# A change to a kernel

A Trainium2 kernel in raw Bass. Each change is traced through the code before it is run; then its result is given, and at the end why.

## The inputs

From the reference program:

~~~python
D_MODEL = 1024
BATCH = 1
SEQ = 512
DEPTH = 1
HEAD_DIM = 64
N_HEADS_A = 4
N_HEADS_C = 4
N_HEADS_D = 4
CONV_CH = 4 * HEAD_DIM
CONV_K = 3
MIX_WIDTH = (N_HEADS_A + N_HEADS_C + N_HEADS_D) * HEAD_DIM + CONV_CH
N_GROUPS = MIX_WIDTH // HEAD_DIM
BLOCK = 128
CMP_LEN = 32
CMP_STRIDE = 16
CMP_HIDDEN = 256
SEL_BLOCK = 64
N_SELECT = 16
NSA_WINDOW = 512
N_NSA_BRANCH = 3
DILATED_CONFIGS = ((128, 1), (512, 4), (2048, 16))
D_FF = -(-(8 * D_MODEL) // (3 * 256)) * 256
A_COLS = N_HEADS_A * HEAD_DIM + 6 * HEAD_DIM + N_NSA_BRANCH * N_HEADS_A
IN_COLS = A_COLS + 3 * CONV_CH + 3 * N_HEADS_C * HEAD_DIM + 3 * N_HEADS_D * HEAD_DIM
NEG_INF = -1e30
FORCE_SCORE = 1e6
RMS_EPS = 1e-6
D_SSM = 512
SSM_GROUP = 16
N_SSM_GROUPS = D_SSM // SSM_GROUP
SSM_STATE = 64
D_ATTN = D_MODEL - D_SSM
N_Q_HEADS = D_ATTN // HEAD_DIM
N_KV_HEADS = 2
Q_PER_KV = N_Q_HEADS // N_KV_HEADS
KV_DIM = N_KV_HEADS * HEAD_DIM
D_IN = D_SSM + D_ATTN + 2 * KV_DIM
WINDOW = 128
N_BUCKETS = 32
def setup_inputs(seed=0):
    out = dict(first_inputs(seed))
    for name, value in second_inputs(seed + 1).items():
        if name != "x":
            out[name + "_2"] = value
    return out
def setup_inputs(seed=0):
    import zlib
    import numpy as np
    out = dict(_drawn_inputs(seed))
    spreads = {}
    factors = {'b_gate': 2.833,
     'g_q_nsa': 8.0,
     'g_k_cmp': 8.0,
     'g_k_slc': 8.0,
     'g_k_win': 8.0,
     'pe_k_cmp': 6.826,
     'g_q_dil': 8.0,
     'g_k_dil': 7.6,
     'g_out': 3.765,
     'g_ffn': 5.037,
     'b_mod_2': 2.922,
     'norm1_w_2': 6.017,
     'lam_re_2': 64.0,
     'lam_im_2': 46.488,
     'log_dt_2': 55.248,
     'ssm_b_re_2': 64.0,
     'ssm_b_im_2': 64.0,
     'ssm_c_re_2': 64.0,
     'ssm_c_im_2': 59.232,
     'b_glu_2': 64.0,
     'q_norm_w_2': 8.0,
     'k_norm_w_2': 8.0,
     'sinks_2': 188.538,
     'out_norm_ssm_2': 63.76,
     'out_norm_attn_2': 63.328,
     'norm2_w_2': 16.169,
     'conv_b_2': 30.72,
     'rel_bias_2': 8.0}
    for name, (base, spread) in spreads.items():
        noise = np.random.default_rng([zlib.crc32(name.encode()), seed]).standard_normal(out[name].shape)
        drawn = base * np.exp(spread * noise) if base else spread * noise
        out[name] = jnp.asarray(drawn.astype(out[name].dtype))
    for name, factor in factors.items():
        out[name] = (out[name] * factor).astype(out[name].dtype)
    return out
~~~

## The kernel

This version passes the check below. Parts that the changes do not touch are left out, as marked.

~~~python
from contextlib import ExitStack
import numpy as np
import concourse.bass as bass
from concourse import mybir
F = mybir.dt.float32
R = mybir.dt.float32r
ACT = mybir.ActivationFunctionType
ALU = mybir.AluOpType
AX = mybir.AxisListType
P = 128
S = 512
D = 1024
KT = D // P
# ... lines 14 to 22 left out
TS = 4
# ... lines 24 to 47 left out
KEPT, NKEPT = layout([("ident", P), ("ind", 8 * 16)])
# ... lines 49 to 73 left out
def round_chunk(act, k, slot, loaded, used, width=CW):
# ... lines 75 to 77 left out
    act.activation(k.whi[:, slot, 0:width], k.raw[:, slot, 0:width], ACT.Copy).then_inc(k.w_hi, 1)
# ... lines 79 to 95 left out
        mm = split_mm(pe, banks[t], hi[:, j, cols], lo[:, j, cols], xhi[:, j, :], xlo[:, j, :], j == 0, j == KT - 1)
# ... lines 97 to 106 left out
class Norm:
    def __init__(self, k, name, acc, root, bank, squares=None):
        self.acc, self.root, self.bank = acc, root, bank
        self.sq = k.sq if squares is None else squares
        self.squared, self.added, self.summed, self.rooted, self.inverted, self.rounded, self.split = (
            k.sem(f"{name}_{what}") for what in
            ("squared", "added", "summed", "rooted", "inverted", "rounded", "split"))
    def act_square(self, act, k, src, j, scale=1.0):
        if j >= 4:
            act.wait_ge(self.added, max(1, j - 4))
        act.activation(self.sq[:, j % 4, :], src, ACT.Square, scale=scale).then_inc(self.squared, 1)
    def add(self, eng, k, j):
        eng.wait_ge(self.squared, j + 1)
        if j == 1:
            ins = eng.tensor_tensor(self.acc[:, :], self.sq[:, 0, :], self.sq[:, 1, :], ALU.add)
        else:
            eng.wait_ge(self.added, j - 1)
            ins = eng.tensor_tensor(self.acc[:, :], self.acc[:, :], self.sq[:, j % 4, :], ALU.add)
        ins.then_inc(self.added, 1)
    def pe_sum(self, pe, k, added, tail):
        pe.wait_ge(self.added, added)
        mm = pe.matmul(self.bank[:, :], k.ones[:, :], self.acc[:, :], start=True, stop=not tail)
        for j in tail:
            pe.wait_ge(self.squared, j + 1)
            mm = pe.matmul(self.bank[:, :], k.ones[:, :], self.sq[:, j % 4, :], start=False, stop=j == tail[-1])
        mm.then_inc(self.summed, 1)
    def act_root(self, act, n, eps_col):
        act.wait_ge(self.summed, 1)
        act.activation(self.root[:, :], self.bank[:, :], ACT.Ln, bias=eps_col, scale=1.0 / (P * n))\
            .then_inc(self.rooted, 1)
        act.wait_ge(self.rooted, 1)
        act.activation(self.root[:, :], self.root[:, :], ACT.Exp, scale=-0.5).then_inc(self.inverted, 1)
def plain_round(act, norm, hi, src, gain):
    act.activation(hi, src, ACT.Copy, scale=gain).then_inc(norm.rounded, 1)
# ... lines 141 to 144 left out
def shifted_dve(dve, k, scaled, rounded, split, x, gain, shift, xhi, xlo):
    def scale(j):
        if j >= 4:
            dve.wait_ge(split, j - 3)
        dve.scalar_tensor_tensor(out=k.sq[:, j % 4, :], in0=x[:, j, :], scalar=gain(j), in1=k.root[:, :],
# ... lines 150 to 161 left out
class FeedForward:
# ... lines 163 to 200 left out
        k, n, bank = self.k, self.down_chunk(half, j), self.k.bank[4 + j % 2]
# ... lines 202 to 212 left out
    def act_up(self, act, i):
# ... lines 214 to 219 left out
        act.activation(self.hhi[:, i % HALF, :], up, ACT.Copy).then_inc(self.rounded, 1)
    def dve_up(self, dve, i, root, between):
# ... lines 222 to 225 left out
        dve.tensor_tensor(gate, k.bank[a][:, :], root, ALU.mult).then_inc(self.gated, 1)
        dve.tensor_tensor(up, k.bank[a + 1][:, :], root, ALU.mult).then_inc(self.freed, 1)
# ... lines 228 to 243 left out
    def act_up_conv(self, act, i, taps, bias):
# ... lines 245 to 254 left out
        act.activation(self.hhi[:, i % HALF, :], k.sq[:, val, :], ACT.Copy).then_inc(self.rounded, 1)
# ... lines 256 to 287 left out
class Modulation:
# ... lines 289 to 348 left out
    def pe_after(self, pe, turn):
# ... lines 350 to 354 left out
        if turn == self.summed_at + 1:
            pe.wait_ge(self.copied, 1)
            for t in range(3):
                mm = pe.transpose(self.k.bank[7][:, P * t:P * t + P], self.acc[:, 0, P * t:P * t + P], self.k.ident)
# ... lines 359 to 377 left out
def attention(k, name, units, branches, sbank, tbank, obank, place):
# ... lines 379 to 386 left out
    def pe_step(pe, g, between=None):
# ... lines 388 to 392 left out
        def turn(u):
# ... lines 394 to 397 left out
            for b in range(len(unit.blocks)):
                mm = pe.transpose(tbank[u % nt][:, P * b:P * b + P], k.prob[:, u % 4, P * b:P * b + P], k.ident)
# ... lines 400 to 453 left out
    def act_step(act, g):
# ... lines 455 to 459 left out
        def move(u):
# ... lines 461 to 466 left out
            act.activation(place(b % 2, unit), tbank[u % nt][:, 0:w].rearrange("p (b q) -> p b q", q=P),
                           ACT.Copy).then_inc(moved, 1)
        def store_pair(p):
            act.wait_ge(summed, p + 1)
            act.activation(branches[2 * p].out, obank[branches[2 * p].group // 2 % no][:, :], ACT.Copy)\
# ... lines 472 to 484 left out
def program(nc, io):
    root_ctx = ExitStack()
    with root_ctx:
# ... lines 488 to 494 left out
        def sb(name, shape, dt=F, ctx=root_ctx):
            return ctx.enter_context(nc.sbuf_tensor(name, shape, dt))
        k.bank = [root_ctx.enter_context(nc.psum_tensor(f"bank{i}", [P, 512], F)) for i in range(8)]
# ... lines 498 to 516 left out
        k.ident = kept[:, KEPT["ident"][0]:KEPT["ident"][1]]
# ... lines 518 to 561 left out
        k.root = sb("root", [P, S], ctx=front_ctx)
# ... lines 563 to 592 left out
        r1 = Norm(k, "r1", x_sum, k.root, k.bank[7])
# ... lines 594 to 656 left out
        with nc.Block() as block:
# ... lines 658 to 687 left out
            def _(act):
# ... lines 689 to 700 left out
                def values_out(to, n, i0, i1):
                    w = in_width(n) // KT
                    for i in range(i0, i1):
                        last = act.activation(to[:, i, :], in_bank(n, i // 2)[:, 256 * (i % 2):256 * (i % 2) + w], ACT.Copy,
                                              scale=r_col[:, i:i + 1])
                    last.then_inc(stored_t, 1)
                for n in range(4):
# ... lines 708 to 710 left out
                    act.activation(k.whi[:, 0, part], k.raw[:, 0, part], ACT.Copy).then_inc(first_hi if n < 3 else k.w_hi, 1)
# ... lines 712 to 722 left out
                act.activation(r_col[:, 0:4], k.bank[7][:, 0:4], ACT.Copy).then_inc(r_set, 1)
# ... lines 724 to 728 left out
                act.activation(hid_parts[:, :], k.bank[7][:, 0:256], ACT.Copy).then_inc(c_copied, 1)
# ... lines 730 to 754 left out
                act.activation(v_cmp[:, :], k.bank[6][0:NCMP, 64:128], ACT.Copy).then_inc(c_root, 1)
# ... lines 756 to 759 left out
                for g in range(att.steps):
# ... lines 761 to 766 left out
                    if 10 <= g < 14:
                        h = g - 10
                        act.wait_ge(t_c, h + 1)
                        act.activation(pcT[:, h, :], k.bank[7][0:NCMP, :], ACT.Copy).then_inc(m_c, 1)
# ... lines 771 to 778 left out
            def _(dve):
# ... lines 780 to 787 left out
                def features_out(n, t):
                    dve.wait_ge(*((tile_made, halves_made(n)) if t == 0 else (k.w_used, n + 1)))
                    tile = 2 * IN[n][1] + t
                    if tile in (T_QC, T_QC + 1):
                        ins = dve.scalar_tensor_tensor(out=proj[:, tile, :], in0=in_bank(n, t)[:, :], scalar=0.125,
                                                       in1=k.root[:, :], op0=ALU.mult, op1=ALU.mult)
                    else:
                        ins = dve.tensor_tensor(proj[:, tile, :], in_bank(n, t)[:, :], k.root[:, :], ALU.mult)
# ... lines 796 to 869 left out
                i0 = KEPT["ident"][0]
# ... lines 871 to 939 left out
            def _(pe):
# ... lines 941 to 950 left out
                def feature_chunk(n):
                    pe.wait_ge(k.w_lo, n + 1)
                    for t in range(2):
# ... lines 954 to 958 left out
                        if n == 1 and t == 0:
                            r1.pe_sum(pe, k, KT - 2, [KT - 1])
# ... lines 961 to 1002 left out
                for i in range(NT):
                    mm = pe.matmul(k.bank[7][:, i:i + 1], k.root[0:1, P * i:P * i + P], k.ones[0:1, 0:1], start=True,
# ... lines 1005 to 1071 left out
                for g in range(att.steps):
# ... lines 1073 to 1086 left out
                    if 9 <= g < 13:
# ... lines 1088 to 1091 left out
                        for i in range(NT):
                            mm = pe.transpose(k.bank[7][0:NCMP, P * i:P * i + P], pc[:, h, i, :], k.ident)
# ... lines 1094 to 1113 left out
            return slice(P if u else 0, S)
        def stick_bank(h, u):
            return k.bank[3 * (h % 2) + u]
        IN2_AT = (0, 1, 4, 2, 3)
        OUT, GU, IN2 = 12, 16, 16 + 2 * (HALF + KT)
        gone(proj_ctx)
        mid_ctx = ExitStack()
        k.sq = sb("squares", [P, 4, S], ctx=mid_ctx)
        k.root = sb("rms_root", [P, S], ctx=mid_ctx)
        square_sum = sb("square_sum", [P, S], ctx=mid_ctx)
        ssm_ctx = ExitStack()
        powers_at = here()
        powers = sb("b_powers", [P, TS, 2, 4, P], ctx=ssm_ctx)
        cols = sb("ssm_cols", [P, 21, 16], ctx=ssm_ctx)
        round_cols = sb("round_cols", [P, 2], ctx=ssm_ctx)
        twist_at = (nc.sbuf_base + 31) // 32 * 32
        twist = sb("ssm_products", [P, 2, S], ctx=ssm_ctx)
        ffn_ctx = ExitStack()
        rows_at = here()
        a_rows = sb("a_rows", [P, 2, S], ctx=ffn_ctx)
        xhi = nc.alloc_sbuf_tensor_at("xhi_ffn1", [P, KT, S], R, offset=o_at)
        circle_at = here()
        xlo = sb("xlo_ffn1", [P, KT, S], R, ffn_ctx)
        lift_at = here()
        modulation = Modulation(k, io, sb, ffn_ctx, pr, mods)
        time_at = here()
# ... lines 1140 to 1146 stand in the diff
                                          "rounded", "split", "added"))
        def stick_out(p):
            return k.bank[2] if p else k.bank[7]
        late_bank = k.bank[5]
        def wide_of(e):
            return k.bank[6 + e % 2] if e < 6 else k.bank[e - 3]
        def out_bank(t):
            return (k.bank[0], k.bank[1]) if t % 2 == 0 else (k.bank[6], k.bank[7])
        shift1, scale1, gate1, shift2, scale2, gate2 = (mods[:, 8 * n:8 * n + 8] for n in range(6))
        g_ffn = pr("g_ffn")
        b_in, col_exp, col_sin, col_den, col_inv, a_made, a_turned, a_moved, cols_made, powered, c_in, lifted, b_out = (
            k.sem(f"ssm_{w}") for w in ("b_in", "exponents", "sines", "denominator", "inverse", "wide", "turned", "rows",
                                        "cols_made", "powers", "c_in", "c_lifted", "b_out"))
        b_scratch = nc.dram_tensor("b_scratch", (2, P, 2 * TS, 2 * P), F, kind="Internal").ap()
        u_scratch = nc.dram_tensor("u_scratch", (2, 2, P, S), F, kind="Internal").ap()
        BESIDE_POWERS, BESIDE_LIFTS = (19, 20, 21), (26, 27, 28, 29)
        POWERS, LIFTS = 6 * (TS - 1), 6 * (TS + 1)
        time_in, time_set, turned, angled, sined, half_sined, circled = (
            k.sem(f"circle_{w}") for w in ("time_in", "time_set", "turns", "angles", "sines", "half_sines", "cosines"))
        time = over("time", [P, S], time_at)
        angles = over("angles", [P, 4, S], o_at)
        half_sines = over("half_sines", [P, 2, S], o_at + 4 * TILE)
        circle = over("cos_sin", [P, 16, 2, NCK], circle_at)
        lift = over("c_lifted", [P, 2, 16, TS + 1, 32], lift_at)
        ssm_c = over("ssm_c", [P, 2, 16, 32], rows_at)
        chunk_time = time[:, :].rearrange("p (c t) -> p c t", t=TS)[:, :, 0]
        clock = k.bank[6][:, 0:NCK]
        border_hi, border_lo = k.sem("border_first_hi"), k.sem("border_first_lo")
        def border_round(act, half, sem):
# ... lines 1176 to 1179 left out
            act.activation(k.whi[:, (IN2 + 1) % 2, part], k.raw[:, (IN2 + 1) % 2, part], ACT.Copy).then_inc(sem, 1)
        def border_rest(dve, half, hi_sem, hi, lo_sem):
            part = slice(CW // 2 * half, CW // 2 * half + CW // 2)
            dve.wait_ge(hi_sem, hi)
            dve.tensor_tensor(k.wlo[:, (IN2 + 1) % 2, part], k.raw[:, (IN2 + 1) % 2, part],
                              k.whi[:, (IN2 + 1) % 2, part].bitcast(F), ALU.subtract).then_inc(lo_sem, 1)
# ... lines 1186 to 1192 left out
        def _(sp):
# ... lines 1194 to 1197 left out
            sp.dma_start(powers[:, 0, :, :, :], io["ssm_b"].rearrange("p (a t n) -> p a t n", a=2, t=4))\
                .then_inc(b_in, 16)
            sp.dma_start(time[:, :], io["time"]).then_inc(time_in, 16)
            for n in range(GU, IN2 + 3):
# ... lines 1202 to 1205 left out
                if GU + 24 <= n < GU + 32:
# ... lines 1207 to 1209 left out
                    sp.dma_start(b_scratch[pair, rows, :, :],
                                 powers[rows, :, :, 2 * pair:2 * pair + 2, :]
# ... lines 1212 to 1216 left out
        def _(pool):
# ... lines 1218 to 1246 left out
            for j in range(1, KT - 1):
                r2.add(pool, k, j)
# ... lines 1249 to 1270 left out
            for j in range(1, KT - 1):
                r3.add(pool, k, j)
            own.pool = chain.n
        @block.scalar
        def _(act):
# ... lines 1276 to 1295 left out
            def stick_store(p):
                act.wait_ge(st_out, p + 1)
                act.activation(o_all[:, 4 + p, :], stick_out(p)[:, :], ACT.Copy).then_inc(st_stored, 1)
# ... lines 1299 to 1320 left out
            for e, j in enumerate(LATE):
                act.wait_ge(gn_scaled, 7 + e)
                act.activation(ghi[:, j, :], o_all[:, j, :], ACT.Copy).then_inc(gn_hi, 1)
            own.act = chain.n
            act.activation(col(DT), pr("log_dt"), ACT.Exp).then_inc(col_exp, 1)
            for t in range(4):
                n = OUT + t + 2
                round_chunk(act, k, n % 2, 16 * (n // 2 + 1), n - 1)
                for j in (2 * t, 2 * t + 1):
                    act.wait_ge(added1, j + 1)
                    plain_round(act, r2, xhi[:, j, :], x[:, j, :], g_ffn[:, j:j + 1])
                for j in (2 * t, 2 * t + 1):
                    r2.act_square(act, k, x[:, j, :], j)
# ... lines 1334 to 1341 left out
            r2.act_root(act, KT, eps_col[:, 0:1])
# ... lines 1343 to 1351 left out
            def sines(b):
                ang, half_sine = angles[:, b, :], half_sines[:, b % 2, :]
                act.wait_ge(angled, b + 1)
# ... lines 1355 to 1360 left out
            for half in range(2):
                for i in range(HALF * half, HALF * half + HALF):
                    ffn.act_up(act, i)
                    if half == 0 and i in (6, 8):
                        act.wait_ge(a_turned, i // 2 - 2)
                        act.activation(a_rows[:, i // 2 - 3, :], k.bank[6][:, :], ACT.Copy).then_inc(a_moved, 1)
                for j in range(KT):
                    if half == 0 or j < KT - 1:
                        ffn.act_weights(act, ffn.down_chunk(half, j) + 2)
                    if half == 1:
                        act.wait_ge(ffn.added, KT + j + 1)
                        r3.act_square(act, k, x[:, j, :], j)
# ... lines 1373 to 1383 left out
            border_round(act, 0, border_hi)
            r3.act_root(act, KT, eps_col[:, 0:1])
            own.act = chain.n
        @block.vector
        def _(dve):
# ... lines 1389 to 1471 left out
            for t in range(4):
# ... lines 1473 to 1477 left out
                for j in (2 * t, 2 * t + 1):
                    plain_rest(dve, r2, j, xlo[:, j, :], x[:, j, :], g_ffn[:, j:j + 1], xhi[:, j, :])
            dve.wait_ge(col_den, 3)
            dve.reciprocal(col(DEN), col(DEN)).then_inc(col_inv, 1)
            dve.wait_ge(r2.inverted, 1)
            def angle(b):
# ... lines 1484 to 1492 left out
                dve.tensor_scalar(ang, ang, 0.5, -0.5, ALU.min, ALU.max).then_inc(angled, 1)
# ... lines 1494 to 1502 left out
            def make_powers(e0, count):
                for e in range(e0, min(e0 + count, POWERS)):
# ... lines 1505 to 1511 left out
                    was, now = (powers[:, m, :, :, :].rearrange("p a t n -> p a (t n)") for m in (n - 1, n))
# ... lines 1513 to 1541 left out
                else:
                    modulation.multiply(dve, 4 - part)
            modulation.set_picks(dve)
            turn = 0
            for half in range(2):
                for i in range(HALF * half, HALF * half + HALF):
                    ffn.dve_up(dve, i, k.root[:, :], lambda part: beside(turn, part))
                    modulation.dve_after(dve, chain, turn)
                    turn += 1
                for j in range(KT):
                    ffn.dve_down(dve, x, half, j)
                    if half == 0 or j < KT - 1:
                        ffn.dve_weights(dve, ffn.down_chunk(half, j) + 2)
                    modulation.multiply(dve, modulation.PLAN[turn])
                    if half == 1:
                        if j == 0:
                            make_lifts(7 * len(BESIDE_LIFTS), LIFTS)
                        if j == 1:
                            dve.wait_ge(time_in, 16)
                            dve.wait_ge(a_moved, 2)
                            dve.tensor_copy(clock, chunk_time).then_inc(time_set, 1)
                            dve.wait_ge(time_set, 1)
                        if 1 <= j < 5:
                            angle(j - 1)
                        if 3 <= j < 7:
                            cosine(j - 3)
# ... lines 1568 to 1574 stand in the diff
                for h in heads:
                    if h >= 2:
                        pe.wait_ge(st_exp, UNITS * (h - 1))
                for kt in range(NT):
                    u, lo, hi = piece(kt)
                    for h in heads:
                        mm = pe.matmul(stick_bank(h, u)[:, lo:hi], head(T_KC, h)[:, P * kt:P * kt + P],
                                       head(T_QC, h)[:, P * kt:S], start=(kt < 3), stop=True,
                                       skip_group_check=(kt == 3))
                        if kt != 2:
                            mm.then_inc(st_z[h % 2], 1)
            def add(out, weights, moving):
                return pe.matmul(out, weights, moving, start=False, stop=True, skip_group_check=True)
            def rest(h):
                kept = [keep[:, h % 2, u, :] for u in range(UNITS)]
                banks = [stick_bank(h, u) for u in range(UNITS)]
                sums = later_sums[:, h % 2, :]
                pe.wait_ge(st_keep, UNITS * h + UNITS)
                add(banks[0][:, 0:S], c("negtri"), kept[0][:, 0:S])
                add(banks[0][:, P:2 * P], neg_ones[:, :], kept[1][:, P:2 * P])
                pe.wait_ge(st_later, 2 * h + 2)
                add(banks[0][:, 2 * P:S], neg_ones[:, :], sums[:, 0:2 * P]).then_inc(st_rest, 1)
                add(banks[1][:, P:S], c("negtri"), kept[1][:, P:S])
                add(banks[1][:, 2 * P:3 * P], neg_ones[:, :], kept[2][:, 2 * P:3 * P])
                add(banks[1][:, 3 * P:S], neg_ones[:, :], sums[:, 2 * P:3 * P]).then_inc(st_rest, 1)
                add(banks[2][:, P:S], c("negtri"), kept[2][:, P:S])
# ... lines 1601 to 1662 left out
            for e, m in enumerate(LATE):
                wide(6 + e, m)
            out_part(1, (1, 2))
            out_part(0, (4, 5)).then_inc(k.w_used, 1)
            out_part(1, (3, 6, 7, 4, 5)).then_inc(k.w_used, 1)
            for t in (2, 3):
                pe.wait_ge(k.w_lo, OUT + t + 1)
                pe.wait_ge(added1, 2 * t - 2)
                out_part(t, (0, 1, 2, 3, 6, 7, 4, 5)).then_inc(k.w_used, 1)
            turn = 0
            for half in range(2):
                for i in range(HALF * half, HALF * half + HALF):
                    ffn.pe_up(pe, i, r2.split if i == 0 else None)
                    if i == 0:
                        r2.pe_sum(pe, k, KT - 2, [KT - 1])
                    if half == 0 and i in (5, 7):
                        a = i // 2 - 2
                        pe.wait_ge(a_made, a + 1)
                        if a == 1:
                            pe.wait_ge(a_moved, 1)
                        for t in range(4):
                            mm = pe.transpose(k.bank[6][:, P * t:P * t + P], twist[:, a, P * t:P * t + P], k.ident)
                        mm.then_inc(a_turned, 1)
                    modulation.pe_after(pe, turn)
                    turn += 1
                for j in range(KT):
# ... lines 1689 to 1696 stand in the diff
        GLU, OUT2 = IN2 + 5, IN2 + 6
        mix_ctx = ExitStack()
        bt = sb("b_turned", [P, 2, S], ctx=mix_ctx)
        sb("cos_sin_room", [P, 16, 2, NCK], ctx=mix_ctx)
        sb("c_lifted_room", [P, 2, 16, TS + 1, 32], ctx=mix_ctx)
        proj2_at = here()
        proj2 = sb("proj2", [P, 9, S], ctx=mix_ctx)
        v2_at = here()
        v2 = sb("v2", [P, NT, P], ctx=mix_ctx)
        y = o_all
        bias_at = here()
        bias2 = sb("bias2", [P, 8, 257], ctx=mix_ctx)
        kx2_at = here()
        kx2 = sb("kx2", [P, S], ctx=mix_ctx)
        v_wide = over("values_by_feature", [P, S], kx2_at)
        k.nmax = sb("nmax2", [P, 32], ctx=mix_ctx)
        k.rsum = sb("rsum2", [P, 32], ctx=mix_ctx)
        xhi = over("xhi_in2", [P, KT, S], o_at, R)
        xlo_at = here()
        xlo = sb("xlo_in2", [P, KT, S], R, mix_ctx)
        hot = over("hot", [33, 384], twist_at)
        rel_rows = over("rel_rows", [P, 384], kx2_at)
        rel = over("rel", [33, 8], v2_at)
        rel_wide = over("rel_wide", [33, 8, 16], v2_at + 32)
        prob2 = over("prob2", [P, 6, 260], xlo_at)
        probT2 = over("probT2", [P, 2, 256 * NT], xlo_at + 6240)
        square_b = over("square_b", [P, S], xlo_at + 4160)
        lag = over("lag_weights", [P, 4, TS, P], twist_at)
        b_rows = [over("b_rows0", [P, 4, 2, 2, P], bias_at), over("b_rows1", [P, 4, 2, 2, P], proj2_at + 4 * TILE)]
        u_rows = powers[:, 1:3, :, :, :].rearrange("p n a t c -> p (n a) t c")
        states = [powers[:, part, :, :, :].rearrange("p n a t c -> p n (a t) c") for part in (slice(0, 4, 3), slice(1, 3))]
        spin_tmp = k.sq[:, :, :].rearrange("p (a s) (t c) -> p a (s t) c", a=2, c=NCK)
        back_tmp = k.sq[:, :, :].rearrange("p n (t c) -> p n t c", c=NCK)
        root_a, root_b = k.root, square_sum
# ... lines 1731 to 1742 left out
        evac2a, evac2v, half_made, bt_made, bt_sb, values_sb, values_turned = (
# ... lines 1744 to 1751 left out
        (v_made, v_turned, v_summed, v_scanned, s_parts, s_made, lag_sum, lag_zero,
         lag_set, lag_skip, y_made, y_sum) = (k.sem(f"ssm_{w}") for w in (
             "inputs", "turned_in", "summed", "scanned", "parts", "states",
             "lag_sums", "lag_zeros", "lag_weights", "lag_skips",
# ... lines 1756 to 1774 left out
        def head_squares2(m):
            return (square_sum, proj2[:, 6, :], proj2[:, 7, :], square_sum, square_b)[m]
# ... lines 1777 to 1784 left out
        def _(sp):
# ... lines 1786 to 1798 left out
                for m in range(TS):
                    sp.dma_start(u_rows[rows_of(m), 2 * pair:2 * pair + 2, :, :].rearrange("p b q c -> p (b q) c"),
                                 across[TS - 1 - m]).then_inc(u_rows_in[pair], 16)
            sp.wait_ge(b_out, 128)
            for pair in range(2):
                powers_of = b_scratch[pair].rearrange("(q r) (m a) c -> m r q (a c)", q=4, a=2)
                for m in range(TS):
                    sp.dma_start(b_rows[pair][rows_of(m), :, :, :, :].rearrange("p q a b n -> p q (a b n)"),
                                 powers_of[m]).then_inc(b_rows_in[pair], 16)
            load_chunk(sp, k, (IN2 + 3) % 2, io["w_in2"][IN2_AT[3]], after_lo=IN2 + 2)
            turn_inputs(0)
            sp.wait_ge(rel_sb, 1)
            sp.dma_start(io["rel_scratch"].rearrange("h (a b) j -> (h a) b j", b=8),
                         rel_rows[:, :].unsqueeze(1).broadcast_to([P, 8, 384])).then_inc(rel_out, 16)
            load_chunk(sp, k, (IN2 + 4) % 2, io["w_in2"][IN2_AT[4]], after_lo=IN2 + 3)
            turn_inputs(1)
            sp.wait_ge(rel_out, 16)
            sp.wait_ge(v_made, 1)
            sp.dma_start(bias2[:, :, 0:256], bass.AP(io["rel_scratch"].tensor, io["rel_scratch"].offset + P - 1,
                                                     [[383, P], [P * 384, 8], [1, 256]])).then_inc(rel_in, 16)
            load_chunk(sp, k, GLU % 2, io["w_glu"], after_lo=GLU - 1)
            for c in range(3):
                load_chunk(sp, k, (OUT2 + c) % 2, io["w_out2"][c], after_lo=OUT2 + c - 1)
            sp.wait_ge(rel_in, 16)
        @block.gpsimd
        def _(pool):
            pool.wait_ge(h3_rounded, KT)
            pool.wait_ge(h3_split, KT)
            pool.wait_ge(hot_in, 32)
            pool.wait_ge(lag_sum, 1)
            nc.clear_and_free_semaphores(feed_sems)
            pool.memset(lag[:, :, :, :], 0.0).then_inc(lag_zero, 1)
        r5 = Norm(k, "r5", square_sum, root_attn, k.bank[7])
        r4 = Norm(k, "r4", sum_b, root_ssm, k.bank[6], ssm_squares)
        sm_gelu, sm_zhi, sm_zlo, sm_made, sm_sig, sm_done = (
            k.sem(f"glu_{w}") for w in ("gelu", "z_rounded", "z_split", "made", "tanh", "done"))
        @block.scalar
        def _(act):
            chain = act_chain(act)
            def next_weights(n):
                act.wait_ge(k.w_loaded[n % 2], 16 * (n // 2 + 1))
                act.wait_ge(k.w_used, n - 1)
                act.activation(k.whi[:, n % 2, :], k.raw[:, n % 2, :], ACT.Copy).then_inc(k.w_hi, 1)
            def first_tile(n, tile, bank):
                if n > IN2:
                    act.wait_ge(half_made, n - IN2)
                if tile < 4:
                    act.activation(by_step(proj2[:, tile, :]), by_chunk(bank[:, :]), ACT.Copy).then_inc(evac2a, 1)
                else:
                    act.activation(proj2[:, tile, :], bank[:, :], ACT.Copy).then_inc(evac2a, 1)
            def square(m):
                act.activation(head_squares2(m)[:, :] if m in (0, 3, 4) else head_squares2(m), proj2[:, HEADS2[m], :],
                               ACT.Square).then_inc(h2_sq, 1)
            def exps(p):
                act.wait_ge(l_maxed, p + 1)
                for r in range(2):
                    i, h, at, _ = local(p, r)
                    s, u = 2 * (p % 3) + r, 2 * p + r
                    act.activation(prob2[:, s, at:257], prob2[:, s, at:257], ACT.Exp, bias=k.nmax[:, u:u + 1],
                                   accum_out=k.rsum[:, u:u + 1]).then_inc(l_exped, 1)
            def move(p):
# ... lines 1860 to 1864 left out
                act.activation(probT2[:, :, at:at + w],
                               turn_bank[p % 2][:, :].rearrange("p (r q) -> p r q", r=2)[:, :, 0:w],
                               ACT.Copy).then_inc(l_moved, 1)
            def output(b):
                act.wait_ge(y_made, b + 1)
                act.activation(by_chunk(y[:, b, :]), by_step(y_bank[:, :]), ACT.Copy).then_inc(y_sum, 1)
            def attn_round(g):
                act.wait_ge(l_stored, g + 1)
                plain_round(act, r5, ahi[:, g, :], y[:, 4 + g, :], o_attn[:, g:g + 1])
                r5.act_square(act, k, y[:, 4 + g, :], g)
            def gate_tanh(t):
                act.wait_ge(sm_made, t + 1)
                act.activation(tanhs[:, t, :], k.bank[6][:, :], ACT.Tanh, bias=b_half[:, t:t + 1], scale=0.5)\
                    .then_inc(sm_sig, 1)
            def ssm_round(t):
                act.wait_ge(sm_done, t + 1)
                plain_round(act, r4, shi[:, t, :], y[:, t, :], o_half[:, t:t + 1])
            def store(g):
                act.wait_ge(l_summed, g + 1)
                act.activation(y[:, 4 + g, :], o_bank[:, :], ACT.Copy).then_inc(l_stored, 1)
            for j in range(KT):
                act.wait_ge(h3_scaled, j + 1)
                act.activation(xhi[:, j, :], k.sq[:, j % 4, :], ACT.Identity, bias=shift1[:, j:j + 1])\
                    .then_inc(h3_rounded, 1)
                if j == 3:
                    border_round(act, 1, k.w_hi)
            act.wait_ge(hot_in, 32)
            act.activation(rel_wide[:, :, :], rel[:, :].unsqueeze(2).broadcast_to([33, 8, 16]), ACT.Copy)\
                .then_inc(rel_spread, 1)
            act.wait_ge(k.w_used, IN2 + 1)
            first_tile(IN2, 0, k.bank[0])
# ... lines 1896 to 1904 stand in the diff
            act.wait_ge(lag_sum, 1)
            act.wait_ge(lag_zero, 1)
            for q in range(4):
                r = slice(32 * q, 32 * q + 32)
                act.activation(lag[r, :, :, 32 * q:32 * q + 32],
                               y_bank[r, :].rearrange("p (b d n) -> p b d n", b=4, d=TS), ACT.Copy).then_inc(lag_set, 1)
            act.wait_ge(evac2a, 3)
            square(0)
            act.wait_ge(k.w_used, IN2 + 3)
            act.wait_ge(rel_out, 16)
            act.activation(v_wide[:, :], k.bank[1][:, :], ACT.Copy).then_inc(values_sb, 1)
            next_weights(IN2 + 4)
            first_tile(IN2 + 3, 4, k.bank[0])
            act.wait_ge(evac2a, 4)
            square(1)
            act.wait_ge(evac2v, 4)
            square(2)
            act.wait_ge(h2_sum, 3)
            act.activation(root_a[0:96, :], k.bank[7][0:96, :], ACT.Ln, bias=eps_col[0:96, 0:1],
                           scale=1.0 / HD).then_inc(h2_root, 1)
            act.wait_ge(h2_root, 1)
            act.activation(root_a[0:96, :], root_a[0:96, :], ACT.Exp, scale=-0.5).then_inc(h2_inv, 1)
            next_weights(GLU)
            first_tile(IN2 + 4, 6, k.bank[0])
            act.wait_ge(evac2a, 5)
            square(3)
            act.wait_ge(k.w_used, IN2 + 5)
            act.activation(proj2[:, 7, :], k.bank[1][:, :], ACT.Copy).then_inc(evac2a, 1)
            act.wait_ge(evac2a, 6)
            square(4)
            for p in range(PAIRS + 1):
# ... lines 1936 to 1957 left out
                if p in (GELU_AT + 1, GELU_AT + 2):
                    for t in (0, 1) if p == GELU_AT + 1 else (2, 3):
                        act.wait_ge(sm_gelu, t + 1)
                        act.activation(zhi[:, t, :], y[:, t, :], ACT.Copy).then_inc(sm_zhi, 1)
# ... lines 1962 to 1979 left out
        def _(dve):
# ... lines 1981 to 1991 left out
            def spin(pair, qs):
                st = states[pair]
                dve.wait_ge(v_made, pair + 1)
# ... lines 1995 to 2035 left out
            def skips():
                dve.wait_ge(lag_set, 4)
                for b in range(4):
                    dve.scalar_tensor_tensor(out=lag[:, b, 0, :], in0=k.ident, scalar=pr("d_skip")[:, b:b + 1],
# ... lines 2040 to 2048 left out
                dve.wait_ge(sm_sig, t + 1)
                dve.scalar_tensor_tensor(out=y[:, t, :], in0=tanhs[:, t, :], scalar=1.0, in1=y[:, t, :], op0=ALU.add,
                                         op1=ALU.mult).then_inc(sm_done, 1)
            def attn_rest(g):
                plain_rest(dve, r5, g, alo[:, g, :], y[:, 4 + g, :], o_attn[:, g:g + 1], ahi[:, g, :])
            def ssm_rest(t):
                plain_rest(dve, r4, t, slo[:, t, :], y[:, t, :], o_half[:, t:t + 1], shi[:, t, :])
            def bias(p):
                if p >= 3:
                    dve.wait_ge(l_turned, p - 2)
                for r in range(2):
                    i, h, at, _ = local(p, r)
                    s, u = 2 * (p % 3) + r, 2 * p + r
                    dve.wait_ge(l_scored, u + 1)
                    dve.tensor_tensor_reduce(prob2[:, s, at:257], score_bank[p % 2][r][:, at:257],
                                             bias2[:, h, at:257], 1.0, NEG, ALU.add, ALU.max,
                                             k.nmax[:, u:u + 1]).then_inc(l_biased, 1)
                dve.wait_ge(l_biased, 2 * p + 2)
                dve.tensor_scalar(k.nmax[:, 2 * p:2 * p + 2], k.nmax[:, 2 * p:2 * p + 2], -1.0, None,
                                  ALU.mult).then_inc(l_maxed, 1)
            def normalise(p):
                dve.wait_ge(l_exped, 2 * p + 2)
                dve.reciprocal(k.rsum[:, 2 * p:2 * p + 2], k.rsum[:, 2 * p:2 * p + 2]).then_inc(l_inverted, 1)
                dve.wait_ge(l_inverted, p + 1)
                for r in range(2):
                    _, _, at, _ = local(p, r)
# ... lines 2075 to 2080 stand in the diff
            dve.wait_ge(border_lo, 1)
            border_rest(dve, 1, k.w_hi, IN2 + 2, k.w_lo)
            chain.link(dve.tensor_scalar(g_heads2[:, 0:4], g_heads2[:, 0:4], HD ** -0.5, None, ALU.mult))
            chain.link(dve.tensor_scalar(b_half, b_half, 0.5, None, ALU.mult))
            chain.link(dve.tensor_scalar(o_half, o_half, 0.5, None, ALU.mult))
            second_tile(IN2, 1)
            next_rest(IN2 + 2)
            spin(0, (0, 1))
            second_tile(IN2 + 1, 3)
            spin(0, (2, 3))
            spin_sums(0)
            next_rest(IN2 + 3)
            scan(0)
            next_rest(IN2 + 4)
            skips()
            spin(1, range(4))
            spin_sums(1)
            for b in (4, 5):
                dve.memset(k.bank[b][:, 256:257], 0.0).then_inc(l_zero, 1)
            dve.wait_ge(values_turned, 1)
            dve.tensor_copy(v2[:, :, :], k.bank[7][:, :].rearrange("p (i n) -> p i n", n=P)).then_inc(evac2v, 1)
            second_tile(IN2 + 3, 5)
            scan(1)
            for part in range(6):
                spin_back(0, part)
            for part in range(3):
# ... lines 2107 to 2151 left out
        def _(pe):
            def features(n, t, js=range(KT)):
                hi = k.whi[:, n % 2, :].rearrange("p (k n) -> p k n", n=256)
                lo = k.wlo[:, n % 2, :].rearrange("p (k n) -> p k n", n=256)
                cols = slice(P * t, P * t + P)
                for j in js:
                    mm = split_mm(pe, k.bank[t][:, :], hi[:, j, cols], lo[:, j, cols], xhi[:, j, :], xlo[:, j, :],
                                  j == 0, j == KT - 1)
                return mm
            def inputs(pair):
                pe.wait_ge(b_rows_in[pair], 16 * TS)
                pe.wait_ge(u_rows_in[pair], 16 * TS)
                for b in range(2):
                    for a in range(2):
                        for q in range(4):
                            at = NCK * (2 * b + a)
                            mm = pe.matmul(in_banks[q][:, at:at + NCK], b_rows[pair][:, q, a, b, :],
                                           u_rows[:, 2 * pair + b, q, :], start=True, stop=True)
                mm.then_inc(v_made, 1)
            def sums2(m, n):
                pe.wait_ge(h2_sq, m + 1)
                sq = head_squares2(m)
                row = m if m < 3 else m - 3
                group_sums(pe, k.bank[7], row, n, sq[:, :] if m in (0, 3, 4) else sq).then_inc(h2_sum, 1)
            def wide2(m):
                pe.wait_ge(h2_inv, 1 if m < 3 else 2)
                if m >= 2:
                    pe.wait_ge(h2_scaled, m)
# ... lines 2180 to 2185 stand in the diff
                    for a in range(2):
                        mm = pe.matmul(y_bank[r, at:at + 32 * TS], bt[:, a, 32 * i:32 * i + 32],
                                       lift[:, a, i, 0:TS, :].rearrange("p d n -> p (d n)"), start=(a == 0),
                                       stop=(a == 1))
                mm.then_inc(lag_sum, 1)
            def lags(b):
                pe.wait_ge(lag_skip, b + 1)
                if b:
                    pe.wait_ge(y_sum, b)
                for d in range(TS):
                    pe.matmul(y_bank[:, NCK * d:S], lag[:, b, d, :], proj2[:, b, 0:S - NCK * d], start=(d == 0),
                              stop=True, skip_group_check=d > 0)
            def from_states(b):
                pe.wait_ge(s_made, 2 * b + 2)
                for t in range(TS):
                    for a in range(2):
                        for q in range(4):
                            r = slice(32 * q, 32 * q + 32)
                            mm = pe.matmul(y_bank[r, NCK * t + 1:NCK * t + NCK], lift[:, a, 4 * b + q, t + 1, :],
                                           states[b // 2][:, a, 4 * (b % 2) + q, 0:NCK - 1], start=False, stop=True,
                                           skip_group_check=True)
                mm.then_inc(y_made, 1)
            def scores(p):
                if p >= 2:
                    pe.wait_ge(l_biased, 2 * p - 2)
                for r in range(2):
# ... lines 2212 to 2216 left out
            def turn(p):
# ... lines 2218 to 2220 left out
                for r in range(2):
                    _, _, at, blocks = local(p, r)
                    for b in range(len(blocks)):
                        mm = pe.transpose(turn_bank[p % 2][:, 256 * r + P * b:256 * r + P * b + P],
                                          prob2[:, 2 * (p % 3) + r, at + P * b:at + P * b + P], k.ident)
                mm.then_inc(l_turned, 1)
            def values(g):
                pe.wait_ge(l_moved, NT * g + NT)
                if g:
                    pe.wait_ge(l_stored, g)
                kv = g // 2
                for kt in range(NT):
                    w = min(S - P * kt, 256)
                    for r in range(2):
                        mm = pe.matmul(o_bank[HD * r:HD * r + HD, P * kt:P * kt + w], v2[:, kt, HD * kv:HD * kv + HD],
                                       probT2[:, r, 256 * kt:256 * kt + w], start=(kt == 0), stop=True,
                                       skip_group_check=kt > 0)
                mm.then_inc(l_summed, 1)
            def glu(t):
                if t == 0:
                    pe.wait_ge(k.w_lo, GLU + 1)
                    pe.wait_ge(sm_zlo, 4)
                else:
                    pe.wait_ge(sm_sig, t)
                hi = k.whi[:, GLU % 2, :].rearrange("p (k n) -> p k n", n=S)
                lo = k.wlo[:, GLU % 2, :].rearrange("p (k n) -> p k n", n=S)
                for j in range(4):
                    mm = split_mm(pe, k.bank[6][:, :], hi[:, j, P * t:P * t + P], lo[:, j, P * t:P * t + P],
                                  zhi[:, j, :], zlo[:, j, :], j == 0, j == 3)
                mm.then_inc(sm_made, 1)
# ... lines 2251 to 2276 stand in the diff
            pe.wait_ge(evac2v, 2)
            features(IN2 + 2, 1).then_inc(k.w_used, 1)
            pe.wait_ge(v_turned, 4)
            inputs(1)
            pe.wait_ge(k.w_lo, IN2 + 4)
            pe.wait_ge(evac2a, 3)
            features(IN2 + 3, 0).then_inc(half_made, 1)
            pe.wait_ge(values_sb, 1)
            for i in range(NT):
                mm = pe.transpose(k.bank[7][:, P * i:P * i + P], v_wide[:, P * i:P * i + P], k.ident)
            mm.then_inc(values_turned, 1)
            features(IN2 + 3, 1).then_inc(k.w_used, 1)
            pe.wait_ge(k.w_lo, IN2 + 5)
            pe.wait_ge(evac2a, 4)
            features(IN2 + 4, 0, range(4))
            pe.wait_ge(evac2v, 4)
            for m in range(3):
                sums2(m, 3)
            features(IN2 + 4, 0, range(4, KT)).then_inc(half_made, 1)
            features(IN2 + 4, 1, range(6))
            pe.wait_ge(v_turned, 8)
            wide2(0)
            wide2(1)
            features(IN2 + 4, 1, range(6, KT)).then_inc(k.w_used, 1)
            pe.wait_ge(h2_done, 2)
            pe.wait_ge(h2_scaled, 2)
# ... lines 2303 to 2339 left out
        r6 = Norm(k, "r6", square_sum, k.root, k.bank[6])
# ... lines 2341 to 2444 left out
        def _(pe):
# ... lines 2446 to 2463 left out
            r4.pe_sum(pe, k, 2, [3])
            from_a(0)
            r5.pe_sum(pe, k, 2, [3])
# ... lines 2467 to 2479 left out
            r6.pe_sum(pe, k, KT - 5, list(range(KT - 4, KT)))
# ... lines 2481 to 2489 left out
def constants():
# ... lines 2491 to 2502 left out
    parts = {"ident": np.eye(P), "negtri": -(p >= q).astype(float), "past": (p < q).astype(float),
# ... lines 2504 to 2608 left out
~~~

## The check

Each version is built for the chip and then run in the instruction-level simulator with its race detector on. The run must end, and the outputs must be finite and agree with the reference within bounds. A version can fail by a data race, a semaphore race, a deadlock, NaN or inf, wrong values, a read of memory that it has not written, or a refusal by the build. The simulator fills memory that was never written with NaN and refuses most reads of bytes that still belong to an earlier tile. The race detector takes semaphore waits and drains, with what follows from them, as order. Queue order serves between TensorE's matmuls and transposes, except in the row-tile case below; on another engine it does not order a compute instruction's write after an earlier compute instruction's read, whatever the distance. It also counts as data races, when nothing orders them, two engines on one PSUM bank and 32-partition quadrant, reads included; two matmuls from different row tiles of one tiling mode into one bank and quadrant; and two Pool instructions in which different Q7 cores both read or both write the same 16 partitions, the cores being counted from each operand's start partition. A wait on an engine's compute instruction covers its earlier compute instructions. Most reads of SBUF or PSUM bytes last written under another tensor's name are refused, padding included.

## Change 1, to the kernel above

~~~diff
--- before.py
+++ after.py
@@ -1140,7 +1140,7 @@
         hhi = over("hhi_half", [P, HALF, S], STICK_END, R)
         hlo = over("hlo_half", [P, HALF, S], STICK_END + HALF * TILE, R)
         ghi, glo = hhi[:, 0:KT, :], hlo[:, 0:KT, :]
-        r2, r3 = Norm(k, "r2", square_sum, k.root, k.bank[6]), Norm(k, "r3", square_sum, k.root, k.bank[6])
+        r2, r3 = Norm(k, "r2", square_sum, k.root, k.bank[6]), Norm(k, "r3", square_sum, k.root, k.bank[0])
         ffn = FeedForward(k, "ffn", GU, io["w_gu"], io["w_down"], xhi, xlo, hhi, hlo, following=2)
         gn_sq, gn_took, gn_log, gn_inv, gn_wide, gn_scaled, gn_hi, gn_lo, added1 = (
             k.sem(f"group_{w}") for w in ("squared", "taken", "logged", "inverted", "spread", "scaled",
@@ -1568,7 +1568,6 @@
                     modulation.dve_after(dve, chain, turn)
                     turn += 1
             own.dve = chain.n
-            border_rest(dve, 0, border_hi, 1, border_lo)
         @block.tensor
         def _(pe):
             def stick_scores(*heads):
@@ -1689,8 +1688,6 @@
                     ffn.pe_down(pe, half, j)
                     modulation.pe_after(pe, turn)
                     turn += 1
-            pe.wait_ge(angled, 4)
-            r3.pe_sum(pe, k, KT - 2, [KT - 1])
         gone(ffn_ctx)
         feed_sems = list(block_sems)
         block_sems.clear()
@@ -1896,9 +1893,6 @@
             next_weights(IN2 + 2)
             act.wait_ge(rel_made, 1)
             act.activation(rel_rows[:, :], k.bank[3][:, 0:384], ACT.Copy).then_inc(rel_sb, 1)
-            for a in range(2):
-                act.wait_ge(bt_made, a + 1)
-                act.activation(bt[:, a, :], k.bank[4 + a][:, :], ACT.Copy).then_inc(bt_sb, 1)
             first_tile(IN2 + 1, 2, k.bank[0])
             next_weights(IN2 + 3)
             first_tile(IN2 + 2, 8, k.bank[0])
@@ -2075,6 +2069,10 @@
                     s, u = 2 * (p % 3) + r, 2 * p + r
                     dve.tensor_scalar(prob2[:, s, at:256], prob2[:, s, at:256], k.rsum[:, u:u + 1], None,
                                       ALU.mult).then_inc(l_normed, 1)
+            for a in range(2):
+                dve.wait_ge(bt_made, a + 1)
+                dve.tensor_copy(bt[:, a, :], k.bank[2 + a][:, :]).then_inc(bt_sb, 1)
+            border_rest(dve, 0, border_hi, 1, border_lo)
             dve.wait_ge(r3.inverted, 1)
             shifted_dve(dve, k, h3_scaled, h3_rounded, h3_split, x, lambda j: scale1[:, j:j + 1],
                         lambda j: shift1[:, j:j + 1], xhi, xlo)
@@ -2180,6 +2178,7 @@
                 row, roots = (m, root_a) if m < 3 else (m - 3, root_b)
                 group_spread(pe, wide_bank[m][:, :], row, roots).then_inc(h2_wide, 1)
             def lag_weights():
+                pe.wait_ge(bt_sb, 2)
                 for i in range(16):
                     r = slice(32 * (i % 4), 32 * (i % 4) + 32)
                     at = 32 * TS * (i // 4)
@@ -2251,26 +2250,27 @@
                 if t == 3:
                     pe.wait_ge(sm_made, 4)
                     pe.sem_inc(k.w_used, 1)
+            pe.wait_ge(angled, 4)
+            for a in range(2):
+                for t in range(4):
+                    mm = pe.transpose(k.bank[2 + a][:, P * t:P * t + P], powers[:, 0, a, t, :], k.ident)
+                mm.then_inc(bt_made, 1)
+            r3.pe_sum(pe, k, KT - 2, [KT - 1])
+            lag_weights()
             pe.wait_ge(k.w_lo, IN2 + 1)
             pe_tiles(pe, k, IN2 % 2, [k.bank[t][:, :] for t in range(2)], xhi, xlo, h3_split).then_inc(k.w_used, 1)
             pe.wait_ge(hot_in, 32)
             pe.wait_ge(rel_spread, 1)
             pe.matmul(k.bank[3][:, 0:384], rel_wide[:, :, :].rearrange("k h r -> k (h r)"), hot[:, :], start=True,
                       stop=True).then_inc(rel_made, 1)
-            for a in range(2):
-                for t in range(4):
-                    mm = pe.transpose(k.bank[4 + a][:, P * t:P * t + P], powers[:, 0, a, t, :], k.ident)
-                mm.then_inc(bt_made, 1)
             pe.wait_ge(k.w_lo, IN2 + 2)
             pe.wait_ge(evac2a, 1)
             features(IN2 + 1, 0).then_inc(half_made, 1)
             pe.wait_ge(evac2v, 1)
             features(IN2 + 1, 1, range(4))
             pe.wait_ge(rel_sb, 1)
-            pe.wait_ge(bt_sb, 2)
             inputs(0)
             features(IN2 + 1, 1, range(4, KT)).then_inc(k.w_used, 1)
-            lag_weights()
             pe.wait_ge(k.w_lo, IN2 + 3)
             pe.wait_ge(evac2a, 2)
             features(IN2 + 2, 0).then_inc(half_made, 1)
~~~

### Trace

1. The hunks in order.
 - `r3` moves from bank 6 to bank 0.
 - DVE loses `border_rest(dve, 0, border_hi, 1, border_lo)` at the feed-forward end.
 - PE loses `wait_ge(angled, 4)` and `r3.pe_sum` there.
 - ACT loses two bank 4/5 to `bt` copies.
 - DVE gains two copies from banks 2/3 to `bt`, then the moved `border_rest`.
 - `lag_weights` gains `pe.wait_ge(bt_sb, 2)`.
 - PE now opens the mix part with `angled`, eight transposes to banks 2/3 (`bt_made`), `r3.pe_sum` and `lag_weights()`. The old transposes, the `bt_sb` wait before `inputs(0)` and the old `lag_weights()` go.

2. Does moving `r3.pe_sum` create a cycle? ACT's `act_root` waits `summed` 1. PE gives it after `angled` 4 and the transposes, which need nothing from ACT's later code. DVE's copies wait `bt_made` 1 and 2, then `border_hi` 1, which ACT raises before `act_root`. `r3.inverted` follows. No cycle appears. A barrier between the parts would trap ACT, but none is printed, and the Pool's guards before its clear suggest that none exists.

3. Bank 0: the Ln reads it, then `pe_tiles` writes it. `pe_tiles` takes `h3_split`, raised by DVE after `r3.inverted`, which follows the Ln. Closed. Earlier readers of banks 0, 2 and 3 are DVE's up-projection steps; `angle(3)` at half 1, j = 4 comes after them on DVE, so `angled` 4 covers them.

4. Is DVE's `bt` write safe? `bt` opens `mix_ctx` where `ffn_ctx` began, over `a_rows`/`ssm_c` (4096 bytes each). The last `make_lifts` stands at j = 0, before `angle(3)` at j = 4. The chain DVE `angled` 4, PE transpose, `bt_made`, DVE copy orders the write. The copies read PSUM and write SBUF in fp32, which is legal for VectorE. `lag_weights` reads `bt` after `bt_sb` 2 and `lift` after the same `angled` 4. The rel matmul reuses bank 3 after `bt_sb` 2. All hold.

5. What else hung on `lag_sum`? Pool waits `h3_rounded` 8, `h3_split` 8, `hot_in` 32 and `lag_sum` 1, then runs `nc.clear_and_free_semaphores(feed_sems)` and `pool.memset(lag...)`. Before the change, `lag_sum` came after PE's `w_lo >= IN2 + 2`, after `inputs(0)`, and after the matmul reading `hot`. Now it precedes all three.

6. Which waits on old semaphores does the clear still need to follow? `feed_sems = list(block_sems)` is taken right after the feed-forward code, where `b_out`, `border_hi`, `border_lo` and `angled` were made by `k.sem`. The body of `k.sem` is left out; the clearing of that list reads as these semaphores.
 - DVE: `dve.wait_ge(border_lo, 1)` stands after `shifted_dve`, so after the eighth `h3_split`. Formerly `border_rest(dve, 1, k.w_hi, IN2 + 2, k.w_lo)` followed it, PE waited for that `w_lo`, and `lag_sum` followed. Now nothing leads from this DVE wait to the clear.
 - SP: `sp.wait_ge(b_out, 128)` precedes the `b_rows` loads. Formerly `inputs(0)` waited `b_rows_in[0]` at 64 before `lag_sum`. Now no path leads from it to Pool; no `hot` load is among the printed lines from that wait on, so `hot_in` does not supply one.
 Both waits are unordered with the clear. If the clear lands first, the wait could stay unmet for ever.

7. The memset has a second gap. `lag` (4·4·128·4 = 8192 bytes) and `hot` (1536 bytes) both start at `twist_at`. PE reads `hot` in the rel matmul, now after `lag_sum` and after `pe_tiles`. Pool's memset may start at the eighth `h3_split`, while PE still has the last `pe_tiles` matmuls. Nothing orders memset and matmul: a data race, and perhaps a read of `hot` bytes last written as `lag`.

8. Remaining places: the lag result stays in `y_bank` until ACT's four copies. Its bank number is left out, but old code already let `inputs(0)`'s readers and feature tiles run beside it, so it is apart from those banks. `border_rest` in its new place still precedes the `border_lo` wait.

9. Weighing: the early `lag_sum` breaks two protections. On Pool's queue the clear stands ahead of the memset, and it conflicts with DVE's `border_lo` wait and SP's `b_out` wait on any schedule. The data race on `hot`/`lag` comes right behind and is the main alternative. The forecast is a semaphore race at the clear.

Verdict before the run: it fails with a semaphore race (chance of passing: 4 in 100).

### Result

The version failed with a semaphore race.

~~~text
SemaphoreRace: Pool (I-6161) clears semaphore 238:ssm_b_out from 128 to 0 and is not ordered after SP (I-6112)'s wait for it >= 128, which this update can make false again: on hardware the wait may pass before that, after it, or never.
~~~

## Trying a fix

Step 6 found this: Pool's clear (I-6161) of semaphore 238, `ssm_b_out`, from 128 to 0 lacks order after SP's wait (I-6112) for 128. Waiting on `v_made` supplies it through `b_rows_in[0]`, and also mends that step's `border_lo` and step 7's `hot` overlap.

~~~diff
--- before.py
+++ after.py
@@ -1824,4 +1824,5 @@
             pool.wait_ge(hot_in, 32)
             pool.wait_ge(lag_sum, 1)
+            pool.wait_ge(v_made, 1)
             nc.clear_and_free_semaphores(feed_sems)
             pool.memset(lag[:, :, :, :], 0.0).then_inc(lag_zero, 1)
~~~

`inputs(0)` raises `v_made` after `b_rows_in[0]` reaches 64, after `w_lo` reaches `IN2 + 2` and after the `hot` matmul, so clear and memset follow all three. `lag_sum` still guards `bt`, which `lag` likely overlaps. No cycle appears: `inputs(0)` needs nothing from `lag_zero`, and the old `lag_sum` also followed it. The remaining risk is the early `y_bank` write, whose bank number is left out, or another hidden user of banks 2 and 3. Chance of passing: 82 in 100.

The patched version passed the check.

The run confirms that `pool.wait_ge(v_made, 1)` orders the clear, with no deadlock; the patched version was not run on a chip. It cures the fault and keeps the early `lag_weights()`. It gives up the start of Pool's clear and memset before `inputs(0)`. ACT's lag copies, which wait for `lag_zero`, stood after `inputs(0)` in any case: `first_tile(IN2 + 2, 8, k.bank[0])` ahead of them waits for `half_made` 2, which PE raises after `inputs(0)`. The orders for `border_lo` and `hot` follow from the code; no run tested them alone.

## Why change 1 failed

A clear has to be ordered after every wait that it can make false; the rule is the message's own. In the passing kernel `lag_weights()` stood after `inputs(0)`, so `lag_sum` carried that order to Pool. A chip would be exposed too: engines synchronise only through semaphores, and the Trainium skill's page on debugging hangs lists unsatisfiable waits as a cause. Whether the clear wins there was not run.

The trace in hindsight. The forecast was right. Step 6 decided it and named the reported semaphore; step 5 prepared it by listing what `lag_sum` used to follow.

Step 8 closes too widely: running beside `inputs(0)` and the feature tiles does not settle bank 3 from the printed lines, and the `rel` matmul now writes bank 3 after the lag products. The pass of the patched version answers that for the checker only. Steps 2, 3 and 8 rest partly on left-out lines: the absence of a barrier, the bank index in `dve_up`, and `y_bank`.

The message shows one pair. The `border_lo` wait (step 6) and the `hot`/`lag` race (step 7) follow from the code but were not run to a report; the patched version passed with both ordered by the same wait.

To carry over. When a producer is moved earlier, list every instruction that used its semaphore as proof of other work, above all a semaphore clear or a reuse of memory, and check that each wait and read it relied on is still ordered before it.
